# A change to a kernel

A Trainium2 kernel in Tile. Each change is traced through the code before it is run; then its result is given, and at the end why.

## The inputs

From the reference program:

~~~python
D_MODEL = 2048
BATCH = 1
SEQ = 256
DEPTH = 1
SSM_HEAD_DIM = 64
SSM_HEADS = D_MODEL // SSM_HEAD_DIM
D_SSM = SSM_HEADS * SSM_HEAD_DIM
SSM_GROUPS = 8
HEADS_PER_GROUP = SSM_HEADS // SSM_GROUPS
D_STATE = 128
CONV_WIDTH = 4
SSD_CHUNK = 128
D_XBC = D_SSM + 2 * SSM_GROUPS * D_STATE
ATT_HEAD_DIM = 128
ATT_HEADS = D_MODEL // ATT_HEAD_DIM
D_ATT = ATT_HEADS * ATT_HEAD_DIM
DILATION_PAIRS = ((128, 1), (512, 4), (2048, 16))
ATT_BLOCK = 128
D_MIX = D_SSM + D_ATT
IN_SPLITS = (D_SSM,
             D_SSM + D_XBC,
             D_SSM + D_XBC + SSM_HEADS,
             D_SSM + D_XBC + SSM_HEADS + D_ATT,
             D_SSM + D_XBC + SSM_HEADS + 2 * D_ATT)
D_IN_PROJ = D_SSM + D_XBC + SSM_HEADS + 3 * D_ATT
D_FF = 4 * D_MODEL
EPS = 1e-6
kernel_name = "hymba_ssd_dilated_swa_sqrelu"
_drawn_inputs = setup_inputs
def setup_inputs(seed: int = 0) -> dict:
    key = jax.random.key(seed)
    ks = jax.random.split(key, 16)
    L = DEPTH
    def gain(k, n):
        return 1.0 + 0.1 * jax.random.normal(k, (L, n), jnp.float32)
    dt0 = jnp.exp(jax.random.uniform(ks[5], (L, SSM_HEADS), jnp.float32,
                                     math.log(1e-3), math.log(1e-1)))
    dt_bias = dt0 + jnp.log(-jnp.expm1(-dt0))
    return {
        "x": jax.random.normal(ks[0], (BATCH, SEQ, D_MODEL), jnp.float32),
        "norm_mix_pre": gain(ks[1], D_MODEL),
        "w_in": jax.random.normal(ks[2], (L, D_MODEL, D_IN_PROJ), jnp.float32) * D_MODEL ** -0.5,
        "conv_w": jax.random.normal(ks[3], (L, CONV_WIDTH, D_XBC), jnp.float32) * CONV_WIDTH ** -0.5,
        "conv_b": 0.01 * jax.random.normal(ks[4], (L, D_XBC), jnp.float32),
        "dt_bias": dt_bias,
        "a_log": jnp.log(jax.random.uniform(ks[6], (L, SSM_HEADS), jnp.float32, 1.0, 16.0)),
        "d_skip": gain(ks[7], SSM_HEADS),
        "ssm_norm_w": gain(ks[8], D_SSM),
        "w_out": jax.random.normal(ks[9], (L, D_MIX, D_MODEL), jnp.float32) * D_MIX ** -0.5,
        "norm_mix_post": gain(ks[10], D_MODEL),
        "norm_mlp_pre": gain(ks[11], D_MODEL),
        "w_up": jax.random.normal(ks[12], (L, D_MODEL, D_FF), jnp.float32) * D_MODEL ** -0.5,
        "w_down": jax.random.normal(ks[13], (L, D_FF, D_MODEL), jnp.float32) * D_FF ** -0.5,
        "norm_mlp_post": gain(ks[14], D_MODEL),
    }
def setup_inputs(seed=0):
    import zlib
    import numpy as np
    out = dict(_drawn_inputs(seed))
    spreads = {}
    factors = {'conv_b': 5.587}
    for name, (base, spread) in spreads.items():
        noise = np.random.default_rng([zlib.crc32(name.encode()), seed]).standard_normal(out[name].shape)
        drawn = base * np.exp(spread * noise) if base else spread * noise
        out[name] = __import__('jax').numpy.asarray(drawn.astype(out[name].dtype))
    for name, factor in factors.items():
        out[name] = (out[name] * factor).astype(out[name].dtype)
    return out
~~~

## The kernel

This version passes the check below. Parts that the changes do not touch are left out, as marked.

~~~python
from collections import deque
from contextlib import ExitStack, contextmanager
import numpy as np
import concourse.bass as bass
import concourse.tile as tile
from concourse import mybir
from concourse._compat import with_exitstack
F32 = mybir.dt.float32
F32R = mybir.dt.float32r
BF16 = mybir.dt.bfloat16
AF = mybir.ActivationFunctionType
ALU = mybir.AluOpType
P = 128
S = 256
D = 2048
NT = S // P
NK = D // P
DSSM = 2048
NG = 8
HPG = 4
HD = 64
NST = 128
NH = 16
DH = 128
DFF = 8192
EPS = 1e-6
COL_Z = 0
COL_X = DSSM
COL_B = COL_X + DSSM
COL_C = COL_B + NG * NST
COL_DT = COL_C + NG * NST
COL_Q = COL_DT + 32
COL_K = COL_Q + NH * DH
COL_V = COL_K + NH * DH
NB = 512
KB = 2
EARLY = 5
MASKED = -1.0e30
PAIRS = ((128, 1), (512, 4), (2048, 16))
AHEAD = 1_000_000
BUFS = 5
RAWS = 4
LAG_DOWN = 3
WARM = 6
STAY = 4
SUMS = 10
FINE = 6
FIRST = 3
UP_SEVENS = (1, 3, 4, 6)
V_SEVENS = (1, 3, 5, 6)
QK_SEVENS = (1, 3, 5)
PAIRS_AHEAD = 4
# ... lines 53 to 58 left out
    two[32:64] = np.eye(32)
    def ln_count(q, k):
        d = q[:, None] - k[None, :]
        n = sum(((d >= 0) & (d <= w) & (d % r == 0)).astype(np.int64) for w, r in PAIRS)
        return np.where(n > 0, np.log(np.maximum(n, 1)), MASKED)
    m0 = ln_count(i, i)
    m1 = ln_count(P + i, np.arange(S))
    return np.concatenate([ident, triu, two, m0, m1], axis=1).astype(np.float32)
@with_exitstack
def hymba_layer(ctx: ExitStack, tc: tile.TileContext, x, norm_mix_pre, w_in, conv_w, conv_b, dt_bias, a_log,
                d_skip, ssm_norm_w, w_out, norm_mix_post, norm_mlp_pre, w_up, w_down, norm_mlp_post,
                consts, out):
    nc = tc.nc
    w_in, w_out, w_up, w_down = w_in[0], w_out[0], w_up[0], w_down[0]
    xt = x[0].rearrange("(t p) d -> p t d", p=P)
    ot = out[0].rearrange("(t p) d -> p t d", p=P)
    cp = ctx.enter_context(tc.tile_pool(name="cp", bufs=1))
    edge = ctx.enter_context(tc.tile_pool(name="edge", bufs=1, side="right"))
    edge.tile([P, 120], F32, name="edge_r")
    wp = ctx.enter_context(tc.tile_pool(name="wp", bufs=1))
    big = ctx.enter_context(tc.tile_pool(name="big", bufs=1))
    pacc = ctx.enter_context(tc.tile_pool(name="pacc", bufs=6, space=bass.MemoryType.PSUM))
    psm = ctx.enter_context(tc.tile_pool(name="psm", bufs=2, space=bass.MemoryType.PSUM))
    dram = ctx.enter_context(tc.tile_pool(name="dram", bufs=1, space=bass.MemoryType.DRAM))
    us = []
    def new_u():
        a, b, c = (big.tile([P, n, 2, S], F32R, name=name)
                   for n, name in ((SUMS, "ua"), (KB, "ub"), (NK - SUMS - KB, "uc")))
        us[:] = [(a, k) for k in range(SUMS)] + [(b, k) for k in range(KB)] + [(c, k) for k in range(NK - SUMS - KB)]
    def u(k):
        t, i = us[k]
        return t[:, i]
    new_u()
    sh = big.tile([P, NK, S], F32R, name="sh")
    sl = big.tile([P, NK, S], F32R, name="sl")
    att = {}
    def part(k):
        return (sh, sl, k) if k < NK else (att["h"], att["l"], k - NK)
    mid = ExitStack()
    fp = mid.enter_context(tc.tile_pool(name="fp", bufs=1))
    ident = cp.tile([P, P], F32, name="ident")
    cst = fp.tile([P, consts.shape[1] - P], F32, name="cst")
    triu = cst[:, 0:P]
    two = cst[:, P:P + 32]
    m0 = cst[:, P + 32:2 * P + 32]
    m1 = cst[:, 2 * P + 32:4 * P + 32]
    ones = cp.tile([P, P], F32, name="ones")
    half = cp.tile([P, 16], F32, name="half")
    cp.tile([P, 80], F32, name="edge_l")
    def bank():
        return pacc.tile([P, NB], F32, name="acc")
    def psmall():
        return psm.tile([P, NB], F32, name="ps")
    def rsqrt_mean(dst, sums, n):
        m = cp.tile(list(sums.shape), F32, name="rm", bufs=2)
        nc.vector.tensor_scalar(m, sums, 1.0 / n, EPS, op0=ALU.mult, op1=ALU.add)
        nc.gpsimd.tensor_tensor(dst, m, half[:, :sums.shape[1]], op=ALU.pow)
    def split(hi, lo, src, scale=None):
        if scale is None:
            return (nc.scalar.activation(hi, src, AF.Copy),
                    nc.vector.tensor_tensor(lo, src, hi.bitcast(F32), op=ALU.subtract))
        return (nc.scalar.activation(hi, src, AF.Copy, scale=scale),
                nc.vector.scalar_tensor_tensor(lo, src, scale, hi.bitcast(F32), op0=ALU.mult, op1=ALU.subtract))
    def fetch(src, k0, c0, step=KB, into=None, pair=None):
        raw = wp.tile([P, KB, NB], F32, name="raw", bufs=RAWS) if into is None else into
        if pair is not None:
            nc.sync.dma_start(raw[:, 0], pair)
            loaded[:] = [nc.sync.dma_start(raw[:, 1], src[(k0 + 1) * P:(k0 + 2) * P, c0:c0 + NB])]
            return raw
        for j in range(0, KB, step):
            rs = slice((k0 + j) * P, (k0 + j + step) * P)
            loaded[:] = [nc.sync.dma_start(raw[:, j:j + step], src[rs, c0:c0 + NB].rearrange("(k p) n -> p k n", p=P))]
        return raw
    loaded = []
    def tmp():
        if "own" in room:
            room["own"].rotate(1)
            return room["own"][0]
        return hp.tile([P, NB], F32, name="r", bufs=4)
    def sum_tile():
        return room["sum"] if "own" in room else hp.tile([P, KB, NB], F32, name="e")
    room = {}
    def in_place_of_u():
        a, b = big.tile([P, SUMS, 2, S], F32R, name="ua"), big.tile([P, KB, 2, S], F32R, name="ub")
        room["sums"] = [a[:, k] for k in range(SUMS)] + [b[:, k] for k in range(KB)]
        c = big.tile([P, NK - SUMS - KB, NB], F32, name="uc")
        room["raw"] = [c[:, k:k + KB] for k in range(0, NK - SUMS - KB, KB)]
        room["turn"] = -RAWS
        room["acts"] = part
        sums_of.clear()
    def tiles_of(t, columns):
        return [t[:, :, c0:c0 + NB] for c0 in columns]
    def beside_up(raws, turn):
        room["sums"] = [v[:, k:k + KB] for k in range(NK // 2, NK, KB) for v in (ah, al)]
        b = hp.tile([P, NT, NB], F32, name="hb")
        room["shared"] = [[b[:, t] for t in range(NT)],
                          [hp.tile([P, NB], F32, name="wpost", bufs=2) for _ in range(NT)]]
        room["raw"], room["turn"], room["acts"], room["chain"] = raws, turn, act_u, True
        sums_of.clear()
    def beside_down():
        a = hp.tile([P, 3 * KB, 2, S], F32R, name="ha")
        b = hp.tile([P, KB, 2, S], F32R, name="hb")
        room["sums"] = [a[:, k] for k in range(3 * KB)] + [b[:, k] for k in range(KB)]
        room["sums"] += [hp.tile([P, 2, S], F32R, name="wpost", bufs=2) for _ in range(2)]
        room["raw"], room["turn"], room["acts"] = [*tiles_of(mws[1], (0, NB))], 0, part
        sums_of.clear()
    def fetch_next(src, k0, c0, pair=None):
        turn = room["turn"]
        room["turn"] += 1
        n = turn % (RAWS + len(room["raw"])) - RAWS
        into = None if turn < 0 or n < 0 else room["raw"][n]
        with ExitStack() as order:
            for last in loaded if room.get("chain") else ():
                order.enter_context(tc.issue_after(last.ins))
            return fetch(src, k0, c0, into=into, pair=pair)
    def parts():
        return [wp.tile([P, KB, NB], F32R, name=n, bufs=BUFS) for n in ("hi", "lo")]
    def fetch_last(src, k0, c0):
        return fetch_next(src, k0, c0)
    product = {}
    behind = []
    line = {}
    @contextmanager
    def in_line():
        with ExitStack() as order:
            for last in line.values():
                order.enter_context(tc.issue_after(last.ins))
            yield
    def split_in_line(hi, lo, raw):
        with in_line():
            line["act"], line["dve"] = split(hi, lo, raw)
    def add_in_line(dst, a, b, op=ALU.add):
        with in_line():
            line["dve"] = nc.vector.tensor_tensor(dst, a, b, op=op)
    pairs = []
    w_v, w_ups, w_downs = w_in[:, COL_V:], [w_up[:, hf * 4096:] for hf in range(2)], [w_down, w_down[4096:]]
    orders = {}
    def order_of(ks, by_seven):
        return [(k, k in by_seven) for k in ks]
    def plan(name, src, n, order, by_seven):
        orders[name, n] = order_of(order, by_seven)
        pairs.extend((src, n * NB, k) for k in order if k in by_seven)
    def next_pair():
        if not pairs:
            return
        src, ca, k = pairs.pop(0)
        cb = slice(ca + NB, ca + 2 * NB)
        d = places[len(paired) % len(places)]
        if len(paired) < len(places):
            nc.gpsimd.dma_start(d[:, 0:1], sh[:, NK - 1, 0:1].bitcast(F32))
        nc.gpsimd.dma_start(d, src[k * KB * P:(k * KB + 1) * P, cb])
        nc.gpsimd.dma_start(d, src[(k * KB + 1) * P:(k * KB + 2) * P, cb], accum_op=ALU.add)
        paired.append((src, ca, k, d))
    paired = []
    places = [dram.tile([P, NB], F32, name=f"pair{i}") for i in range(PAIRS_AHEAD + 1)]
    def pair_of(src, ca, k):
        next_pair()
        s_, c_, k_, d = paired[turn_of["pair"]]
        assert (s_ is src) and (c_, k_) == (ca, k), (c_, k_, ca, k)
        turn_of["pair"] += 1
        return d
    turn_of = {"pair": 0}
    def weights(src, k0, c0, fetch=fetch):
        with tc.high_priority(offset=AHEAD):
            raw = fetch(src, k0, c0)
            hi, lo = parts()
            if fetch is fetch_next:
                split_in_line(hi, lo, raw)
                return hi, lo
            line.clear()
            with ExitStack() as order:
                while behind:
                    order.enter_context(tc.issue_after(behind.pop().ins))
                split(hi, lo, raw)
        return hi, lo
    waiting = deque()
    def pump(n=1):
        for _ in range(n):
            if waiting:
                work = waiting.popleft()
                if next(work, work) is not work:
                    waiting.append(work)
    def drain():
        while waiting:
            pump()
    def row_tile(dst, t, parts, k0, acts, begin, end):
        hi, lo = parts
        ts = slice(t * P, (t + 1) * P)
        for j in range(KB):
            a_h, a_l, r = acts(k0 * KB + j)
            nc.tensor.matmul(dst, a_h[:, r, ts], hi[:, j], start=begin and j == 0, stop=False)
            nc.tensor.matmul(dst, a_h[:, r, ts], lo[:, j], start=False, stop=False)
            product[t] = nc.tensor.matmul(dst, a_l[:, r, ts], hi[:, j], start=False, stop=end and j == KB - 1)
    def row_tiles(src, c0, ks, acc, acts, first=True, last=True, lag=0, at_end=None, pumps=1, fetch=fetch):
        held = {}
        n = len(ks)
        for i in range(n + lag):
            if i < n:
                held[i] = weights(src, ks[i] * KB, c0, fetch)
            for t, at in ((0, i), (1, i - lag)):
                if not 0 <= at < n:
                    continue
                row_tile(acc[t], t, held[at], ks[at], acts, first and at == 0, last and at == n - 1)
                if at == n - 1 and at_end:
                    at_end(t, acc[t])
            pump(pumps)
    def gemm_tokens(src, c0, acts, nk, lag=0, at_end=None, pumps=1):
        acc = [bank() for _ in range(NT)]
        row_tiles(src, c0, range(nk // KB), acc, acts, True, True, lag, at_end, pumps)
        return acc
    sums_of = {}
    def sums_of_acts(k):
        if k in sums_of:
            return sums_of[k]
        places = room["sums"][2 * len(sums_of):][:2]
        h_, l_, r = room["acts"](k * KB)
        with tc.high_priority(offset=AHEAD):
            a, c = (tmp().rearrange("p (i s) -> p i s", s=P) for _ in range(2))
            ah_, al_ = (v[:, r:r + KB].bitcast(F32).rearrange("p j (t s) -> p j t s", t=NT) for v in (h_, l_))
            nc.vector.tensor_tensor(a.rearrange("p (j t) s -> p j t s", t=NT), ah_, al_, op=ALU.add)
            nc.vector.tensor_tensor(c[:, 0:2], a[:, 0::3], a[:, 1:2].to_broadcast([P, 2, P]), op=ALU.subtract)
            nc.vector.tensor_tensor(c[:, 2], a[:, 0], c[:, 1], op=ALU.add)
            nc.vector.tensor_tensor(c[:, 3], a[:, 2], c[:, 2], op=ALU.subtract)
            ch, cl = (v.rearrange("p b (t s) -> p (b t) s", t=NT) for v in places)
            split(ch, cl, c)
        sums_of[k] = ch, cl
        return ch, cl
    def seven(src, ca, cb, k, acc, more, first, last):
        ch, cl = sums_of_acts(k)
        h_, l_, r = room["acts"](k * KB)
        with tc.high_priority(offset=AHEAD):
            raw_a = fetch_next(src, k * KB, ca)
# ... lines 291 to 305 left out
        def block(j, t):
            return tuple(v[:, r + j, t * P:(t + 1) * P] for v in (h_, l_))
        def summed(i):
            return ch[:, i], cl[:, i]
        for dst, (a_h, a_l), (hi, lo), j, own in (
# ... lines 311 to 316 left out
            nc.tensor.matmul(dst, a_l, hi[:, j], start=False, stop=own and last)
    def combine_new(dst, more):
        with tc.high_priority(offset=AHEAD):
            a, b = dst
            u = tmp()
            nc.scalar.activation(a[0], more[0], AF.Copy)
            nc.vector.tensor_tensor(u, a[0], more[2], op=ALU.subtract)
            nc.vector.tensor_tensor(a[1], more[3], u, op=ALU.add)
            nc.vector.tensor_tensor(b[0], more[1], u, op=ALU.add)
            nc.vector.tensor_tensor(b[1], more[3], b[0], op=ALU.add)
# ... lines 327 to 338 left out
    def unit(src, n, order, last, acc, more, combine, lag=0, at_end=(None, None), first=True, ending=None,
             ready=None):
        cols = n if isinstance(n, tuple) else (n * NB, (n + 1) * NB)
        sevens = [k for k, by_seven in order if by_seven]
        for i, (k, by_seven) in enumerate(order):
            if i + 1 < len(order) and order[i + 1][1]:
                sums_of_acts(order[i + 1][0])
            if by_seven:
                if k == sevens[0]:
                    drain()
                    if ready:
                        ready()
                seven(src, *cols, k, acc, more, k == sevens[0], k == sevens[-1])
            else:
                for b in range(2):
                    row_tiles(src, cols[b], [k], acc[b::2], room["acts"], first and i == 0, False,
                              fetch=fetch_next)
            if k == sevens[-1]:
                combine(more)
        for b in range(2):
            if b and ending:
                ended.append(ending(cols[b], last, acc))
            else:
                row_tiles(src, cols[b], last, acc[b::2], room["acts"], False, True, lag if b else 0, at_end[b],
                          fetch=fetch_last if b else fetch_next)
    def features():
        return [bank().rearrange("p (b s) -> p b s", b=2) for _ in range(4)]
    def products(acc, hi, lo, k0, order):
        for f, j in order:
            nc.tensor.matmul(acc[f], hi[:, j, f * P:(f + 1) * P], u(k0 + j), start=k0 + j == 0, stop=False,
                             skip_group_check=True)
        for f, j in order:
            nc.tensor.matmul(acc[f][:, 0], lo[:, j, f * P:(f + 1) * P], u(k0 + j)[:, 0], start=False,
                             stop=k0 + j == NK - 1, skip_group_check=True)
    def gemm_features(src, c0, begun=None, pumps=(1,)):
        acc = features()
        for k0 in range(0, NK, KB):
            hi, lo = weights(src, k0, c0) if k0 or begun is None else begun
            edges = k0 in (0, NK - KB)
            for fs in [(f,) for f in range(4)] if edges else [range(4)]:
                products(acc, hi, lo, k0, [(f, j) for f in fs for j in range(KB)])
            pump(pumps[k0 // KB % len(pumps)])
        return acc
    def added(dst, acc):
        with tc.high_priority(offset=AHEAD):
            for f, a in enumerate(acc):
                nc.scalar.activation(dst[:, f], a[:, 1], AF.Copy)
                nc.vector.tensor_tensor(dst[:, f], a[:, 0], dst[:, f], op=ALU.add)
    def act_u(k):
        t, i = us[k]
        return t[:, :, 0], t[:, :, 1], i
    sq1 = cp.tile([P, NT, 4], F32, name="sq1")
    rstd = cp.tile([P, NT], F32, name="rstd")
    par = cp.tile([P, P], F32, name="par")
    cw = fp.tile([P, 4, 32], F32, name="cw")
    bias_b = fp.tile([P, 32], F32, name="bias_b")
    a_b = fp.tile([P, 32], F32, name="a_b")
    skip_b = fp.tile([P, 32], F32, name="skip_b")
# ... lines 397 to 400 left out
    xp = xp_.enter_context(tc.tile_pool(name="xp", bufs=1, side="right", reuse_waits="tile"))
    xs0 = xp.tile([P, NT, D], F32, name="xs0")
    pre = xp.tile([16, P], F32, name="pre")
    rows = xp.tile([64, P], F32, name="rows")
    crow = xp.tile([P, P], F32, name="crow")
    def warm(n):
        p = psmall()
        for _ in range(n):
            nc.tensor.matmul(p[:, 0:P], ones, ones, start=True, stop=True)
    def load_x(k0):
        cs = slice(k0 * P, (k0 + KB) * P)
        nc.sync.dma_start(xs0[:, :, cs], xt[:, :, cs])
    def load_parameters():
        for r, src in enumerate((norm_mlp_pre, ssm_norm_w)):
            nc.sync.dma_start(rows[16 * r:16 * r + 16], src[0].rearrange("(k p) -> k p", p=P))
        nc.sync.dma_start(rows[32:64], conv_b[0].rearrange("(k p) -> k p", p=P))
        nc.sync.dma_start(crow, conv_w[0].rearrange("w (k p) -> (w k) p", p=P))
        nc.sync.dma_start(cst, consts[:, P:])
        for dst, src in ((bias_b, dt_bias), (a_b, a_log), (skip_b, d_skip)):
            nc.sync.dma_start(dst, src[0].partition_broadcast(P))
    def turn_parameters():
        q = psmall()
        nc.tensor.transpose(q[:, 0:64], rows, ident[0:64, 0:64])
        nc.tensor.transpose(q[:, P:2 * P], crow, ident)
        nc.vector.tensor_copy(par[:, 16:80], q[:, 0:64])
        nc.vector.tensor_copy(cw.rearrange("p a b -> p (a b)"), q[:, P:2 * P])
    spare = [bank() for _ in range(2)]
    def turn_x(k0):
        q = [psmall() for _ in range(KB)] if k0 % (2 * KB) else spare
        for f in range(KB):
            for t in range(NT):
                ks = slice((k0 + f) * P, (k0 + f + 1) * P)
                nc.tensor.transpose(q[f][:, t * P:(t + 1) * P], xs0[:, t, ks], ident)
        return q
    def split_x(k0, q, f):
        return split(u(k0 + f)[:, 0], u(k0 + f)[:, 1], q[f][:, :S], w_pre[:, k0 + f:k0 + f + 1])
    def squares(i):
        c, t = divmod(i, NT)
        junk = xp.tile([P, NB], BF16, name="junk", bufs=2)
        nc.scalar.activation(junk, xs0[:, t, c * NB:(c + 1) * NB], AF.Square, accum_out=sq1[:, t, c:c + 1])
    def first_block():
        acc = features()
        raws = {}
        def load(k0):
            raws[k0] = fetch(w_in, k0, COL_B, step=1 if k0 < FINE else KB)
        def part(k0, hi, lo, js):
            split(hi[:, js], lo[:, js], raws[k0][:, js])
        load_x(0)
# ... lines 449 to 456 left out
        hi, lo = parts()
        for f in range(KB):
            split_x(0, q, f)
            part(0, hi, lo, slice(f, f + 1))
        for k0 in range(0, NK, KB):
            k1, k2 = k0 + KB, k0 + 2 * KB
# ... lines 463 to 474 left out
            if k1 >= FINE:
                part(k1, hi, lo, slice(0, KB))
            for f in range(KB):
                behind[:] = split_x(k1, q, f)
                if k1 < FINE:
                    part(k1, hi, lo, slice(f, f + 1))
            if k0 >= 4:
                squares(k0 // KB - 2)
        return acc
    nc.scalar.activation(rstd, half[:, 0:NT], AF.Copy)
    with tc.high_priority(offset=2 * AHEAD), tc.manual_schedule():
# ... lines 486 to 493 left out
    sq = cp.tile([P, NT], F32, name="sq")
    nc.vector.tensor_reduce(sq, sq1, axis=mybir.AxisListType.X, op=ALU.add)
    rsqrt_mean(rstd, sq, D)
    def over_partitions(dst, col):
        p = psmall()
        for t in range(NT):
            dg = cp.tile([P, P], F32, name="dg", bufs=2)
            nc.vector.tensor_scalar(dg, ident, col[:, t:t + 1], None, op0=ALU.mult)
            nc.tensor.matmul(p[:, t * P:(t + 1) * P], ones, dg, start=True, stop=True)
        nc.vector.tensor_copy(dst, p[:, :S])
    rbc = cp.tile([P, S], F32, name="rbc")
    rbq = fp.tile([P, S], F32, name="rbq")
    mp = mid.enter_context(tc.tile_pool(name="mp", bufs=1))
    ssd = ExitStack()
    sp1 = ssd.enter_context(tc.tile_pool(name="sp1", bufs=1, side="right", reuse_waits="tile"))
    dt = fp.tile([P, NT, 32], F32, name="dt")
    dA = fp.tile([P, NT, 32], F32, name="dA")
    acs = fp.tile([P, NT, 32], F32, name="acs")
    eacs = fp.tile([P, 32], F32, name="eacs")
    toend = fp.tile([P, 32], F32, name="toend")
    acs_d = dram.tile([32, S], F32, name="acs_d")
    def steps():
        raw = sp1.tile([P, NK, 32], F32, name="raw_dt")
        nc.scalar.dma_start(raw, w_in[:, COL_DT:COL_DT + 32].rearrange("(k p) n -> p k n", p=P))
        wdt = sp1.tile([P, NK, 64], F32R, name="wdt")
        split(wdt[:, :, 0:32], wdt[:, :, 32:64], raw)
        yield
        yield
# ... lines 522 to 525 left out
        both = sp1.tile([64, S], F32, name="both")
# ... lines 527 to 531 left out
        y = sp1.tile([P, NT, 32], F32, name="dt_y")
# ... lines 533 to 535 left out
        e = sp1.tile([P, NT, 32], F32, name="dt_e")
        nc.vector.scalar_tensor_tensor(e, y, -1.0, y, op0=ALU.mult, op1=ALU.min)
        nc.scalar.activation(e, e, AF.Exp)
        r = sp1.tile([P, NT, 32], F32, name="dt_r")
        nc.vector.tensor_scalar(r, e, 2.0, None, op0=ALU.add)
        nc.vector.reciprocal(r, r)
        s = sp1.tile([P, NT, 32], F32, name="dt_s")
        nc.vector.tensor_mul(s, e, r)
        q = sp1.tile([P, NT, 32], F32, name="dt_q")
        nc.vector.tensor_mul(q, s, s)
        h = sp1.tile([P, NT, 32], F32, name="dt_h")
# ... lines 547 to 549 left out
        nc.vector.scalar_tensor_tensor(h, h, 2.0, s, op0=ALU.add, op1=ALU.mult)
        nc.vector.scalar_tensor_tensor(dt, y, 0.0, h, op0=ALU.max, op1=ALU.add)
        ea = sp1.tile([P, 32], F32, name="dt_a")
        nc.scalar.activation(ea, a_b, AF.Exp)
        yield
        for t in range(NT):
            nc.vector.scalar_tensor_tensor(dA[:, t], dt[:, t], -1.0, ea, op0=ALU.mult, op1=ALU.mult)
        yield
        yield
# ... lines 559 to 569 left out
        rowed = sp1.tile([32, S], F32, name="rowed")
        nc.vector.tensor_copy(rowed, p[:32, :S])
        nc.scalar.dma_start(acs_d, rowed)
    def conv_block(c0, ft0, acc=None):
        first = acc
        acc = acc or gemm_features(w_in, c0)
        dst = mp.tile([P, 4, S], F32, name="cT", bufs=5)
        for b in range(2):
            added(dst[:, 2 * b:2 * b + 2], acc[2 * b:2 * b + 2])
        if first:
            waiting.append(first_conv(dst, ft0))
        else:
            conv(dst, ft0)
        return dst
    def first_conv(dst, ft0):
        for _ in range(FIRST):
            yield
        over_partitions(rbc, rstd)
        nc.vector.tensor_scalar(rbq, rbc, DH ** -0.5, None, op0=ALU.mult)
        conv(dst, ft0)
    def conv(dst, ft0):
        for b in range(2):
            pad = sp1.tile([P, 2, S + 3], F32, name="pad", bufs=2)
# ... lines 593 to 603 left out
    def gate_block(c0):
        acc = gemm_tokens(w_in, c0, act_u, NK)
        dst = mp.tile([P, NT, NB], F32, name="tk", bufs=3)
        for t in range(NT):
            nc.scalar.activation(dst[:, t], acc[t], AF.Silu, scale=rstd[:, t:t + 1])
        return dst
    def ssd_group(sp, g, bT, cT, xT, z):
        hs = slice(HPG * g, HPG * (g + 1))
        bc = sp.tile([P, HPG, S], F32, name="bc")
# ... lines 613 to 618 left out
        cbm = sp.tile([P, NT, P], F32, name="cbm")
        nc.vector.tensor_tensor(cbm, p[:, :S].rearrange("p (c i) -> p c i", c=NT),
                                triu[:, None, :].to_broadcast([P, NT, P]), op=ALU.mult)
        bn = sp.tile([P, P], F32, name="bn")
# ... lines 623 to 627 left out
        xs = sp.tile([P, NT, HPG, HD], F32, name="xs")
        nc.scalar.activation(xs.rearrange("p c r d -> p c (r d)"), p, AF.Copy)
        xdt = sp.tile([P, NT, HPG, HD], F32, name="xdt")
        for c in range(NT):
            nc.vector.tensor_tensor(xdt[:, c], xs[:, c], dt[:, c, hs, None].to_broadcast([P, HPG, HD]), op=ALU.mult)
        xdd = sp.tile([P, HPG, HD], F32, name="xdd")
        nc.gpsimd.tensor_tensor(xdd, xdt[:, 0], toend[:, hs, None].to_broadcast([P, HPG, HD]), op=ALU.mult)
# ... lines 635 to 646 left out
        st = sp.tile([P, HPG * HD], F32, name="st")
# ... lines 648 to 650 left out
        yo = sp.tile([P, HPG, HD], F32, name="yo")
# ... lines 652 to 658 left out
        yg = sp.tile([P, NT, HPG * HD], F32, name="yg")
# ... lines 660 to 662 left out
        gs = sp.tile([P, NT], F32, name="gs")
        for c in range(NT):
            junk = sp.tile([P, HPG * HD], BF16, name="gj")
            nc.scalar.activation(junk, yg[:, c], AF.Square, accum_out=gs[:, c:c + 1])
        gr = sp.tile([P, NT], F32, name="gr")
# ... lines 668 to 680 left out
    sp = ssd.enter_context(tc.tile_pool(name="sp", bufs=2, side="right", reuse_waits="tile"))
# ... lines 682 to 693 left out
    def attention(ap, h, qT, kT, v):
# ... lines 695 to 702 left out
        for j, s in enumerate(pair):
            sm = ap.tile([P, 3 * P], F32, name="sm", bufs=4)
            mx = ap.tile([P, 2], F32, name="mx", bufs=4)
            den = ap.tile([P, 2], F32, name="den", bufs=4)
# ... lines 707 to 723 left out
        for j, p in enumerate(turned):
            pair[j] = ap.tile([P, 3 * P], F32, name="pT", bufs=4)
# ... lines 726 to 733 left out
    def queries(c0, scale, pumps=(1,)):
        acc = gemm_features(w_in, c0, pumps=pumps)
        dst = mp.tile([P, 4, S], F32, name="cT", bufs=5)
        for b in range(2):
            d = dst[:, 2 * b:2 * b + 2]
            added(d, acc[2 * b:2 * b + 2])
            nc.vector.tensor_tensor(d, d, scale[:, None, :].to_broadcast([P, 2, S]), op=ALU.mult)
        return dst
    def keys_too(hb, pumps=(1,)):
        return queries(COL_Q + hb * NB, rbq, pumps), queries(COL_K + hb * NB, rbc, pumps)
    def sums_ahead():
        for k in V_SEVENS:
            sums_of_acts(k)
            yield
    def place_of_sums():
        room["sum"] = mp.tile([P, 4, S], F32, name="cT", bufs=5).rearrange("p (k f) s -> p k (f s)", k=KB)
    def eight_banks():
        more = [psmall(), bank(), psmall(), bank()]
        return [bank() for _ in range(2 * NT)], more
    def turned_heads(t, dst, r, p, later):
        for _ in range(later):
            yield
        with tc.issue_after(product[0].ins), tc.issue_after(product[1].ins):
            for f in range(4):
                nc.tensor.transpose(p[:, f * P:(f + 1) * P], r[:, f * P:(f + 1) * P], ident)
        nc.scalar.activation(dst[:, :, t * P:(t + 1) * P], p.rearrange("p (f s) -> p f s", f=4), AF.Copy)
    def keys_by_tokens(hb, order, last, acc, more):
        room["own"] = deque(mp.tile([P, NT, NB], F32, name="tk", bufs=3)[:, t] for t in range(NT))
        if hb == 1:
            place_of_sums()
            rstq.append(mp.tile([P, NT], F32, name="rstq"))
            nc.vector.tensor_scalar(rstq[0], rstd, DH ** -0.5, None, op0=ALU.mult)
        rows, both = [], []
        def ready():
            if not more:
                more.extend(f() for f in (psmall, bank, psmall, bank))
            rows[:] = [mp.tile([P, NT, NB], F32, name="tk", bufs=3) for _ in range(2)]
            both[:] = [mp.tile([P, 4, S], F32, name="cT", bufs=5) for _ in range(2)]
        def end(b):
            def at_end(t, a):
                with tc.high_priority(offset=AHEAD):
                    v = rows[b][:, t]
                    nc.vector.tensor_tensor(v, a, v, op=ALU.subtract if b else ALU.add)
                    nc.scalar.activation(v, v, AF.Copy, scale=(rstd if b else rstq[0])[:, t:t + 1])
                waiting.append(turned_heads(t, both[b], v, a, 1 - b))
            return at_end
        unit(w_in, (COL_Q + hb * NB, COL_K + hb * NB), order_of(order, QK_SEVENS), last, acc, more,
             lambda x: combine_new([[v[:, t] for t in range(NT)] for v in rows], x), 0, (end(0), end(1)),
             ready=ready)
        return both
    rstq = []
    def two_values(vb, acc, more):
        room["own"] = deque(mp.tile([P, NT, NB], F32, name="tk", bufs=3)[:, t] for t in range(NT))
        if vb:
            place_of_sums()
        values = [mp.tile([P, NT, NB], F32, name="tk", bufs=3) for _ in range(2)]
        def end(b):
            def at_end(t, a):
                with tc.high_priority(offset=AHEAD):
                    v = values[b][:, t]
                    nc.vector.tensor_tensor(v, a, v, op=ALU.subtract if b else ALU.add)
                    nc.scalar.activation(v, v, AF.Copy, scale=rstd[:, t:t + 1])
            return at_end
        unit(w_v, vb, orders["v", vb], (7,), acc, more,
             lambda x: combine_new([[v[:, t] for t in range(NT)] for v in values], x), 0, (end(0), end(1)))
        return values
    def heads(hb, qT, kT, v):
        for j in (0, 2):
            waiting.append(attention(ap, 4 * hb + j, qT[:, j:j + 2], kT[:, j:j + 2],
                                     v[:, :, j * DH:(j + 2) * DH].rearrange("p t (j d) -> p t j d", j=2)))
# ... lines 804 to 806 left out
    bigr = ctx.enter_context(tc.tile_pool(name="bigr", bufs=1, side="right", reuse_waits="tile"))
    ah = att["h"] = bigr.tile([P, NK, S], F32R, name="ah")
    al = att["l"] = bigr.tile([P, NK, S], F32R, name="al")
    ap_ = ExitStack()
    ap = ap_.enter_context(tc.tile_pool(name="ap", bufs=2, side="right", reuse_waits="tile"))
    room["sums"] = [v[:, k:k + KB] for k in range(NK // 2, NK, KB) for v in (ah, al)]
    room["raw"], room["turn"], room["acts"] = [], 0, act_u
    waiting.append(sums_ahead())
    with tc.high_priority(offset=AHEAD):
# ... lines 816 to 831 left out
    ssq = cp.tile([P, NT, 4], F32, name="ssq")
    ssh = cp.tile([P, NT, 4], F32, name="ssh")
    rm = cp.tile([P, NT], F32, name="rmix")
    rmlp = cp.tile([P, NT], F32, name="rmlp")
    rff = cp.tile([P, NT], F32, name="rff")
    def inverse_root(dst, m):
        nc.scalar.activation(m, m, AF.Sqrt)
        nc.vector.reciprocal(dst, m)
    def sums_but_last(sums, t):
        some = cp.tile([P, 1], F32, name="some", bufs=4)
        nc.vector.tensor_reduce(some, sums[:, t, 0:3], axis=mybir.AxisListType.X, op=ALU.add)
        nc.vector.tensor_scalar(some, some, D * EPS, None, op0=ALU.add)
        return some
    def scale_of(dst, sums, some, t):
        m = cp.tile([P, 1], F32, name="mean", bufs=2)
        nc.vector.tensor_scalar(m, sums[:, t, 3:4], some, 1.0 / D, op0=ALU.add, op1=ALU.mult)
        nc.gpsimd.tensor_tensor(dst[:, t:t + 1], m, half[:, 0:1], op=ALU.pow)
    def columns(n):
        return slice(n * NB, (n + 1) * NB)
    def in_mw(n):
        return [[mw_at(t, columns(n + b)) for t in range(NT)] for b in range(2)]
    def combine_onto(n, more):
        with tc.high_priority(offset=AHEAD):
# ... lines 855 to 865 left out
    def mixed(n, t, acc):
        cs = columns(n)
        nc.vector.tensor_tensor(mw_at(t, cs), acc, mw_at(t, cs), op=ALU.subtract if n % 2 else ALU.add)
        junk = hp.tile([P, NB], F32, name="junk")
        nc.scalar.activation(junk, mw_at(t, cs), AF.Square, accum_out=ssq[:, t, n:n + 1])
        nc.vector.tensor_mul(mw_at(t, cs), mw_at(t, cs), wpost[n])
    def mix_to_up(c0, ks, acc):
        up = [bank() for _ in range(NT)]
        banks, turned = [], {}
        weighed = hp.tile([P, NT, NB], F32, name="e")
        room_w = big.tile([P, SUMS, 2, S], F32R, name="ua").rearrange("p k b s -> p k (b s)")
        def tile_of(src, k, c0, at=None):
            raw = fetch(src, k * KB, c0)
            hi, lo = parts() if at is None else (room_w[:, at + KB * i:at + KB * (i + 1)] for i in range(2))
            split(hi, lo, raw)
            return hi, lo
        def out(t, i):
            row_tile(acc[1 + 2 * t], t, o[i], ks[i], part, False, i == len(ks) - 1)
        def weigh(i):
            w[i] = tile_of(w_up, i % 8, i // 8 * NB)
        def rows(t, i):
            row_tile(up[t], t, w[i], i, act_u, i == 0, i == NK // KB - 1)
        def mix(t, n):
            m = mw_at(t, columns(n))
            nc.vector.tensor_tensor(m, acc[n - 2 + 2 * t], m, op=ALU.subtract if n % 2 else ALU.add)
        def mix_square(t, n):
            junk = hp.tile([P, NB], F32, name="junk")
            nc.scalar.activation(junk, mw_at(t, columns(n)), AF.Square, accum_out=ssq[:, t, n:n + 1])
        def weight(t, n):
            nc.vector.tensor_mul(mw_at(t, columns(n)) if n == 2 else weighed[:, t], mw_at(t, columns(n)), wpost[n])
        def add(t, n):
            cs = columns(n)
            nc.vector.scalar_tensor_tensor(of_h(t, cs), weighed[:, t] if n == 3 else mw_at(t, cs), rm[:, t:t + 1],
                                           of_h(t, cs), op0=ALU.mult, op1=ALU.add)
        def turn(t, n):
            if len(banks) < 3:
                banks.append([bank() if banks else psmall() for _ in range(2)])
            p = turned[t, n] = banks[len(turned) % 3]
            for f in range(4):
                k = 4 * n + f
                nc.tensor.transpose(p[f % 2][:, f // 2 * P:(f // 2 + 1) * P], of_h(t, slice(k * P, (k + 1) * P)), ident)
        def take(t, i):
            for k in (2 * i, 2 * i + 1):
                f = k % 4
                split(*(u(k)[:, b, t * P:(t + 1) * P] for b in range(2)),
                      turned[t, k // 4][f % 2][:, f // 2 * P:(f // 2 + 1) * P], w_mlp[:, k:k + 1])
        def square(t, n):
            junk = hp.tile([P, NB], F32, name="junk")
            nc.scalar.activation(junk, of_h(t, columns(n)), AF.Square, accum_out=ssh[:, t, n:n + 1])
        o, w = {}, {}
        with tc.high_priority(offset=AHEAD), tc.manual_schedule():
# ... lines 917 to 930 left out
            out(0, 3)
            mix(0, 3)
            weight(0, 2)
            weigh(0)
            out(1, 0)
            mix_square(0, 3)
            out(1, 1)
            scale_of(rm, ssq, first3[0], 0)
            weigh(1)
            add(0, 0)
            out(1, 2)
            add(0, 1)
            turn(0, 0)
            weigh(2)
            square(0, 0)
            out(1, 3)
            new_u()
            take(0, 0)
            square(0, 1)
            mix(1, 3)
            turn(0, 1)
            take(0, 1)
            take(0, 2)
            rows(0, 0)
            mix_square(1, 3)
            rows(0, 1)
            scale_of(rm, ssq, first3[1], 1)
            add(0, 2)
            take(0, 3)
            add(1, 0)
            weigh(3)
            square(0, 2)
            weight(1, 3)
            rows(0, 2)
            add(1, 1)
            square(1, 0)
            turn(1, 0)
            turn(0, 2)
            take(1, 0)
            rows(0, 3)
            take(0, 4)
            take(1, 1)
            turn(1, 1)
            rows(1, 0)
            square(1, 1)
            rows(1, 1)
            weight(1, 2)
            take(1, 2)
            add(1, 2)
            weigh(4)
            turn(1, 2)
            add(1, 3)
            take(0, 5)
            take(1, 3)
            rows(1, 2)
            rows(0, 4)
            turn(1, 3)
            square(1, 2)
            weight(0, 3)
            add(0, 3)
            take(1, 4)
            rows(1, 3)
            weigh(5)
            take(1, 5)
            weigh(6)
            turn(0, 3)
            rows(1, 4)
            rows(0, 5)
            take(1, 6)
            square(0, 3)
            weigh(7)
            take(0, 6)
            rows(1, 5)
            take(0, 7)
            square(1, 3)
            rows(1, 6)
            scale_of(rmlp, ssh, sums_but_last(ssh, 0), 0)
            rows(0, 6)
            weigh(8)
            take(1, 7)
            rows(0, 7)
            rows(1, 7)
            scale_of(rmlp, ssh, sums_but_last(ssh, 1), 1)
        for t in range(NT):
            waiting.append(first_hidden(t, up[t]))
        pump(NT)
        return w[8]
    in_place_of_u()
    acc = [bank() for _ in range(2 * NT)]
    for k in range(EARLY):
        for b in range(2):
            row_tiles(w_out, b * NB, [k], acc[b::2], part, k == 0, False, pumps=1,
                      fetch=fetch_next)
    assert not waiting
    ap_.close()
    nc.scalar.activation(cp.tile([P, 1], F32, name="mean", bufs=2), al[:, NK - 1, 0:1].bitcast(F32), AF.Sqrt, scale=0.0, bias=ones[:, 0:1])
    mid.close()
    hp = ctx.enter_context(tc.tile_pool(name="hp", bufs=1, reuse_waits="tile"))
    hs = []
    def new_h():
        hs[:] = [hp.tile([P, NT, n * NB], F32, name=name) for n, name in ((3, "ha"), (1, "hb"))]
    def of_h(t, cs):
        i, c0 = divmod(cs.start, 3 * NB)
        return hs[i][:, t, c0:c0 + cs.stop - cs.start]
    mws = [None, None]
    def new_mw(i, dt=F32):
        mws[i] = hp.tile([P, NT, D // 2], dt, name=f"mw{i}")
        return mws[i]
    def mw_at(t, cs):
        i, c0 = divmod(cs.start, D // 2)
        return mws[i][:, t, c0:c0 + cs.stop - cs.start]
    hp.tile([P, S], F32, name="edge_h")
    new_h()
    new_mw(0)
    new_mw(1)
    wpost = {}
    def load_wpost(src, n):
        wpost[n] = hp.tile([P, NB], F32, name="wpost", bufs=2)
        nc.scalar.dma_start(wpost[n], src[0][columns(n)].partition_broadcast(P))
    for n in range(2):
        load_wpost(norm_mix_post, n)
    nc.scalar.dma_start(hs[0], xt[:, :, :3 * NB])
    nc.scalar.dma_start(hs[1], xt[:, :, 3 * NB:])
    more = [psmall(), bank(), psmall(), bank()]
    def whole(n):
        def at_end(t, a):
            with tc.high_priority(offset=2 * AHEAD):
                mixed(n, t, a)
        return at_end
    unit(w_out, 0, orders["out", 0], (14, 15), acc, more,
         lambda x: combine_new(in_mw(0), x), 0, (whole(0), whole(1)), first=False)
    for n in (2, 3):
        load_wpost(norm_mix_post, n)
    acc, more = more, acc
    first3 = {}
    ended = []
    def hidden(k, r):
        nc.scalar.activation(r, r, AF.Square)
        d_h, d_l, i = part(k)
        split(d_h[:, i:i + 2], d_l[:, i:i + 2], r)
    def first_hidden(t, acc):
        ts = slice(t * P, (t + 1) * P)
        r = hp.tile([P, NB], F32, name="r", bufs=4)
        nc.vector.tensor_scalar(r, acc, 0.0, rmlp[:, t:t + 1], op0=ALU.max, op1=ALU.mult)
        nc.scalar.activation(r, r, AF.Square)
        yield
        p = psmall()
        for f in range(4):
            nc.tensor.transpose(p[:, f * P:(f + 1) * P], r[:, f * P:(f + 1) * P], ident)
        split(sh[:, 0:4, ts], sl[:, 0:4, ts], p.rearrange("p (f s) -> p f s", f=4))
    unit(w_out, 2, orders["out", 2], (11, 13, 14, 15), acc, more,
         lambda x: combine_new(in_mw(2), x), ending=mix_to_up)
    begun = ended.pop()
    over_partitions(rbc, rmlp)
    h_d = dram.tile([P, NT, D], F32, name="h_d")
    def finish(t, acc):
        with tc.high_priority(offset=(1 + t) * AHEAD):
            cs = columns(3)
            m, some = (cp.tile([P, 1], F32, name="mean", bufs=2) for _ in range(2))
            nc.vector.tensor_scalar(some, first3[t], 1.0 / D, None, op0=ALU.mult)
            nc.vector.tensor_add(mw_at(t, cs), acc, mw_at(t, cs))
            junk = hp.tile([P, NB], F32, name="junk")
            nc.vector.tensor_tensor_reduce(junk, mw_at(t, cs), mw_at(t, cs), 1.0 / D, some, ALU.mult, ALU.add, m)
            inverse_root(rff[:, t:t + 1], m)
            nc.vector.tensor_mul(mw_at(t, cs), mw_at(t, cs), wpost[3])
            if t:
                p = psmall()
                with tc.issue_after(product[t].ins):
                    nc.tensor.matmul(p, ident, of_h(t, columns(0)), start=True, stop=False)
                dg = cp.tile([P, P], F32, name="dg", bufs=2)
                nc.scalar.activation(dg, ident, AF.Copy, scale=rff[:, t:t + 1])
                nc.tensor.matmul(p, dg, mw_at(t, columns(0)), start=False, stop=True)
                o = tmp()
                nc.scalar.activation(o, p, AF.Copy)
                nc.scalar.dma_start(ot[:, t, columns(0)], o)
            pieces = (slice(512, 768), slice(768, 1024), slice(1024, 1536), slice(1536, 2048))
            for n, cs in enumerate(pieces if t else (columns(0), *pieces)):
                nc.vector.scalar_tensor_tensor(of_h(t, cs), mw_at(t, cs), rff[:, t:t + 1], of_h(t, cs),
                                               op0=ALU.mult, op1=ALU.add)
                (nc.sync if t else (nc.sync, nc.scalar)[n % 2]).dma_start(ot[:, t, cs], of_h(t, cs))
    def onto(n):
        def at_end(t, acc):
            m = mw_at(t, columns(n))
            nc.vector.tensor_tensor(m, acc, m, op=ALU.subtract if n % 2 else ALU.add)
        return at_end
    def copies(dst, src, step):
        for n in range(4):
            for t in range(NT):
                with tc.issue_after((line.get("act") or product[1]).ins):
                    nc.scalar.dma_start(dst(t, columns(n)), src(t, columns(n)))
                if (n * NT + t + 1) % step == 0:
                    yield
    def out_of_place():
        yield from copies(in_dram, of_h, 4)
        beside_up([*(v for m in mws for v in tiles_of(m, (0, NB)))], -2 * RAWS)
        for k in UP_SEVENS:
            sums_of_acts(k)
            yield
    def in_dram(t, cs):
        return h_d[:, t, cs]
    def up_end(fb, b):
        def at_end(t, acc):
            with tc.high_priority(offset=AHEAD):
                r = tmp() if t else hp.tile([P, NB], F32, name="junk")
                nc.vector.tensor_tensor(r, acc, room["shared"][b][t], op=ALU.subtract if b else ALU.add)
                nc.scalar.activation(r, r, AF.Relu, scale=rmlp[:, t:t + 1])
                nc.scalar.activation(r, r, AF.Square)
            waiting.append(turned(t, 4 * fb, r, acc, 1 - b))
        return at_end
    def turned(t, k, r, p, later):
        for _ in range(later):
            yield
        ts = slice(t * P, (t + 1) * P)
        with tc.high_priority(offset=AHEAD):
            with tc.issue_after(product[0].ins), tc.issue_after(product[1].ins):
                for f in range(4):
                    nc.tensor.transpose(p[:, f * P:(f + 1) * P], r[:, f * P:(f + 1) * P], ident)
            d_h, d_l, i = part(k)
            split(d_h[:, i:i + 4, ts], d_l[:, i:i + 4, ts], p.rearrange("p (f s) -> p f s", f=4))
    waiting.appendleft(out_of_place())
    acc = gemm_features(w_up, NB, begun)
    for b in range(2):
        r = hp.tile([P, 2, S], F32, name="r", bufs=4)
        added(r, acc[2 * b:2 * b + 2])
        nc.vector.scalar_tensor_tensor(r, r, 0.0, rbc[:, None, :].to_broadcast([P, 2, S]), op0=ALU.max, op1=ALU.mult)
        hidden(4 + 2 * b, r)
    drain()
    acc, more = [bank() for _ in range(2 * NT)], [psmall(), bank(), psmall(), bank()]
    for hf in range(2):
        if hf:
            a = hp.tile([P, 3 * KB, NB], F32, name="ha")
            beside_up([*(a[:, k:k + KB] for k in range(0, 3 * KB, KB))], 0)
        for fb in range(0 if hf else 2, 8, 2):
            unit(w_ups[hf], fb, orders[("up", hf), fb], (7,), acc, more,
                 lambda x: combine_new(room["shared"], x), 0, (up_end(fb, 0), up_end(fb + 1, 1)))
            acc, more = more, acc
        if hf == 0:
            beside_down()
            unit(w_down, 0, orders[("down", 0), 0], (14, 15), acc, more,
                 lambda x: combine_new(in_mw(0), x), 0, (onto(0), onto(1)))
            room["raw"], room["turn"] = [], 0
            m = new_mw(1, F32R)
            room["sums"] += [m[:, t, c0:c0 + NB].rearrange("p (b s) -> p b s", b=2) for c0 in (0, NB) for t in range(NT)]
            unit(w_down, 2, orders[("down", 0), 2], (12, 14, 15), more, acc,
                 lambda x: (new_mw(1), combine_new(in_mw(2), x)), 0, (onto(2), onto(3)))
    new_h()
    room["chain"] = False
    def complete(n):
        def at_end(t, acc):
            m = mw_at(t, columns(n))
            nc.vector.tensor_add(m, acc, m)
            junk = hp.tile([P, NB], F32, name="junk")
            nc.scalar.activation(junk, m, AF.Square, accum_out=ssq[:, t, n:n + 1])
            nc.vector.tensor_mul(m, m, wpost[n])
            if n == 2:
                first3[t] = sums_but_last(ssq, t)
        return at_end
    in_place_of_u()
    for n in range(2):
        load_wpost(norm_mlp_post, n)
    unit(w_downs[1], 0, orders[("down", 1), 0], (14, 15), acc, more,
         lambda x: combine_onto(0, x), 0, (complete(0), complete(1)))
    for n in (2, 3):
        load_wpost(norm_mlp_post, n)
    waiting.append(copies(of_h, in_dram, 1))
    unit(w_downs[1], 2, orders[("down", 1), 2], (10, 12, 14, 15), more, acc,
         lambda x: combine_onto(2, x), LAG_DOWN, (complete(2), finish))
_INS = ['x', 'norm_mix_pre', 'w_in', 'conv_w', 'conv_b', 'dt_bias', 'a_log', 'd_skip', 'ssm_norm_w', 'w_out',
        'norm_mix_post', 'norm_mlp_pre', 'w_up', 'w_down', 'norm_mlp_post']
def kernel(**inputs):
    import concourse.bacc as _bacc
    from concourse.bass_utils import run_bass_kernel_spmd as _run
    nc = _bacc.Bacc("TRN2", target_bir_lowering=False, num_devices=1)
    given = {name: np.ascontiguousarray(inputs[name]) for name in _INS}
    given["consts"] = constants()
    arrays, args = {}, []
    for name, a in given.items():
        arrays[f"in_{name}_dram"] = a
        args.append(nc.dram_tensor(f"in_{name}_dram", a.shape, mybir.dt.from_np(a.dtype), kind="ExternalInput").ap())
    args.append(nc.dram_tensor("out_0_dram", (1, S, D), F32, kind="ExternalOutput").ap())
    with tile.TileContext(nc) as tc:
        hymba_layer(tc, *args)
    r = _run(nc, [arrays], core_ids=[0])
    return r.results[0]["out_0_dram"]
~~~

## The check

Each version is built for the chip and then run in the instruction-level simulator with its race detector on. The run must end, and the outputs must be finite and agree with the reference within bounds. A version can fail by a data race, a semaphore race, a deadlock, NaN or inf, wrong values, a read of memory that it has not written, or a refusal by the build. The simulator fills memory that was never written with NaN and refuses most reads of bytes that still belong to an earlier tile. Tile gives a tile its slot at its first write; tiles of one tag take their slots in the order in which the code first writes them, while other ready work may be reordered; a deadlock over slots is found when the kernel is built.

## Change 1, to the kernel above

~~~diff
--- before.py
+++ after.py
@@ -160,7 +160,7 @@
         b = hp.tile([P, KB, 2, S], F32R, name="hb")
         room["sums"] = [a[:, k] for k in range(3 * KB)] + [b[:, k] for k in range(KB)]
         room["sums"] += [hp.tile([P, 2, S], F32R, name="wpost", bufs=2) for _ in range(2)]
-        room["raw"], room["turn"], room["acts"] = [*tiles_of(mws[1], (0, NB))], 0, part
+        room["raw"], room["turn"], room["acts"] = [mws[1], mws[2]], 0, part
         sums_of.clear()
     def fetch_next(src, k0, c0, pair=None):
         turn = room["turn"]
@@ -1032,17 +1032,18 @@
     def of_h(t, cs):
         i, c0 = divmod(cs.start, 3 * NB)
         return hs[i][:, t, c0:c0 + cs.stop - cs.start]
-    mws = [None, None]
+    mws = {}
     def new_mw(i, dt=F32):
-        mws[i] = hp.tile([P, NT, D // 2], dt, name=f"mw{i}")
+        mws[i] = hp.tile([P, NT, NB if i else 2 * NB], dt, name=f"mw{i}")
         return mws[i]
     def mw_at(t, cs):
-        i, c0 = divmod(cs.start, D // 2)
+        i = max(0, cs.start // NB - 1)
+        c0 = cs.start - (i + 1) * NB if i else cs.start
         return mws[i][:, t, c0:c0 + cs.stop - cs.start]
     hp.tile([P, S], F32, name="edge_h")
     new_h()
-    new_mw(0)
-    new_mw(1)
+    for i in range(3):
+        new_mw(i)
     wpost = {}
     def load_wpost(src, n):
         wpost[n] = hp.tile([P, NB], F32, name="wpost", bufs=2)
@@ -1122,7 +1123,7 @@
                     yield
     def out_of_place():
         yield from copies(in_dram, of_h, 4)
-        beside_up([*(v for m in mws for v in tiles_of(m, (0, NB)))], -2 * RAWS)
+        beside_up([*tiles_of(mws[0], (0, NB)), mws[1], mws[2]], -2 * RAWS)
         for k in UP_SEVENS:
             sums_of_acts(k)
             yield
@@ -1147,6 +1148,11 @@
                     nc.tensor.transpose(p[:, f * P:(f + 1) * P], r[:, f * P:(f + 1) * P], ident)
             d_h, d_l, i = part(k)
             split(d_h[:, i:i + 4, ts], d_l[:, i:i + 4, ts], p.rearrange("p (f s) -> p f s", f=4))
+    def onto_new_mw(more):
+        room["raw"], room["turn"] = [], 0
+        new_mw(1)
+        new_mw(2)
+        combine_new(in_mw(2), more)
     waiting.appendleft(out_of_place())
     acc = gemm_features(w_up, NB, begun)
     for b in range(2):
@@ -1168,11 +1174,10 @@
             beside_down()
             unit(w_down, 0, orders[("down", 0), 0], (14, 15), acc, more,
                  lambda x: combine_new(in_mw(0), x), 0, (onto(0), onto(1)))
-            room["raw"], room["turn"] = [], 0
-            m = new_mw(1, F32R)
-            room["sums"] += [m[:, t, c0:c0 + NB].rearrange("p (b s) -> p b s", b=2) for c0 in (0, NB) for t in range(NT)]
+            room["raw"], room["turn"] = [new_mw(2)], 0
+            room["sums"] += [v.rearrange("p (b s) -> p b s", b=2) for v in (new_mw(1, F32R)[:, t] for t in range(NT))]
             unit(w_down, 2, orders[("down", 0), 2], (12, 14, 15), more, acc,
-                 lambda x: (new_mw(1), combine_new(in_mw(2), x)), 0, (onto(2), onto(3)))
+                 onto_new_mw, 0, (onto(2), onto(3)))
     new_h()
     room["chain"] = False
     def complete(n):
~~~

### Trace

1. The hunks, in order.
- `beside_down`: the raw list becomes the whole tiles `mws[1]`, `mws[2]`.
- `mws` becomes a dict. `mw0` stays [128, 2, 1024]. `mw1` shrinks to [128, 2, 512], and tag `mw2` of that shape is new. `mw_at` is re-indexed.
- `out_of_place`: the raw list becomes two halves of `mws[0]`, then `mws[1]`, `mws[2]`.
- New `onto_new_mw`: empties `room["raw"]`, makes new `mw1` and `mw2` tiles, calls `combine_new`.
- Second down unit of `hf == 0`: a new `mw2` tile is a raw place, and `room["sums"]` gains two places from a new F32R `mw1` instead of four.

2. `mw_at` by hand, `i = max(0, cs.start // NB - 1)`.
- start 0: i 0, c0 0. start 512: i 0, c0 512.
- start 1024: i 1, c0 = 1024 − 1024 = 0. start 1536: i 2, c0 = 1536 − 1536 = 0.
- `finish` pieces: 512:768 gives mw0[512:768], 768:1024 gives mw0[768:1024], 1024:1536 fills mw1, 1536:2048 fills mw2.
No printed slice crosses a tile edge. `combine_onto` is partly left out.

3. Space and shapes. Before: 8192 + 8192 bytes per partition. After: 8192 + 4096 + 4096, the same 16384. A raw place must be [P, KB, NB] = [128, 2, 512] F32, and `mws[1]`, `mws[2]` are [P, NT, NB] with NT = 2. `raw[:, 0]`, `raw[:, 1]` and `raw[:, j:j + step]` fit. `new_mw(2)` defaults to F32, so the `nc.sync` load does not cast; the Trainium skill (DMA: Bandwidth & Descriptors) allows casts only from GpSimd. The sum places are [128, 512] F32R viewed as [128, 2, 256], and `rearrange("p b (t s) -> p (b t) s")` gives [128, 4, 128], matching `c`.

4. First writers of the first `mw1`, `mw2`. `combine_new(in_mw(2), x)` writes `a[0]`, `a[1]` (mw1, t = 0, 1) and `b[0]`, `b[1]` (mw2) before `mix(t, n)` reads them. All 4096 bytes of each are covered. Their later use as raw places in `beside_up` and `beside_down` is on the same tile objects, four and two entries as before, and Tile tracks those accesses per tile.

5. The generator expression: is `new_mw(1, F32R)` called once or per t? In `(new_mw(1, F32R)[:, t] for t in range(NT))` only `range(NT)` is evaluated at creation. The element runs on every trip.
- t = 0: tile A, tag `mw1`, view A[:, 0].
- t = 1: tile B, tag `mw1`, view B[:, 1].
The old line bound `m = new_mw(1, F32R)` once. Pool `hp` has `bufs=1` and `new_mw` passes no `bufs`, so A and B share one slot of 4096 bytes.

6. Are A and B ever written? `beside_down` gives 6 + 2 + 2 = 10 places, indices 0 to 9, and clears `sums_of`. `places = room["sums"][2 * len(sums_of):][:2]` hands out two per new k. `sums_of` is not cleared between the two down units, so ten places serve five distinct k. The sixth distinct k takes indices 10 and 11, which are A[:, 0] as `ch` and B[:, 1] as `cl`.
The `plan` calls for ("down", 0) are left out, so the count of distinct k is not printed. The printed lines bound it: the passing code adds four places here, and the change keeps two while turning the other 4096 bytes into a raw place.
- Five or fewer: A and B are never written and take no slot.
- Six: A and B are both used.
- Seven: `places` is empty for the seventh k and `ch, cl = (...)` fails to unpack, after the sixth was traced.
Keeping two places points to six.

7. The sixth k, followed through. `split(ch, cl, c)` without scale emits:
- `nc.scalar.activation(hi, src, AF.Copy)`: first write of A, which takes the `mw1` slot once the first `mw1` tile has no readers left.
- `nc.vector.tensor_tensor(lo, src, hi.bitcast(F32), op=ALU.subtract)`: first write of B, reading A.
B gets the slot only when A is released, and A is released after all its accessors. One accessor of A is this subtraction, the instruction that needs B's slot. It waits for itself. The printed matmul of `seven`, `nc.tensor.matmul(dst, a_l, hi[:, j], ...)`, reads B through `summed(i)` and so stands behind it. No schedule frees the slot, and a deadlock over slots is found when the kernel is built.

8. The new raw tile R = `new_mw(2)`. `n = turn % (RAWS + 1) - RAWS` gives −4, −3, −2, −1, 0 for turns 0 to 4, so turns 4, 9, 14 and so on load into R and the others into the `raw` tag. R's first write waits for readers of the first `mw2` tile, among them splits of the previous down unit, which are all traced earlier and do not depend on R. Reloads at turn 9 wait for the split of turn 4 by tile tracking. Each load writes both k rows before the split reads them.

9. `onto_new_mw`. It runs at `k == sevens[-1]`, after `seven` has fetched. It sets `room["raw"] = []`, so `n = turn % 4 - 4` is negative and the last row tiles (12, 14, 15) never use R. Fetches for non-seven k after the last seven also avoid R. The new `mw2` is first written by `b[0] = more[1] + u`, which waits for R's release. R's readers are all traced before, so this wait ends. The new `mw1` is first written by `nc.scalar.activation(a[0], more[0], AF.Copy)` and needs B released; B's readers are the `seven` matmuls, also earlier. `onto(2)`, `onto(3)` call `mw_at` at run of `at_end`, after the dict holds the new tiles. Tag write order for `mw2` is first tile, R, new tile, as coded.

10. After that, `hf == 1` uses `ha` for raws and the first sums in `ah`, `al`. `complete(n)` and `finish` read mw0, mw1, mw2, with the indices of step 2.

11. Weighing. Indexing, shapes, space and the R tile close. The open fault is two live tiles A and B on the single `mw1` slot, with one instruction reading A and first-writing B. It is independent of schedule and is reached once a sixth distinct k asks for sums, which the added places exist to serve. The alternatives are a pass if only five k occur, or a build error if seven occur. The forecast is a slot deadlock reported at build.

Verdict before the run: it deadlocks (chance of passing: 7 in 100).

### Result

The version deadlocked.

~~~text
DeadlockException: Deadlock detected!
Tile uc_11920 (needed by I-12122, InstDMACopy from kernel.py::130) is waiting for a slot of tag 'uc' (without tag= or offset=, a tile's tag is its name) of pool 'big' (bufs=1); all of that tag's slots are held by uc_7348.
Tile mw1_9716 (needed by I-10145, InstTensorTensor from kernel.py::119) is waiting for a slot of tag 'mw1' (without tag= or offset=, a tile's tag is its name) of pool 'hp' (bufs=1); all of that tag's slots are held by mw1_9715.
Tile hi_10369 (needed by I-10371, InstActivation from kernel.py::118) is waiting for a slot of tag 'hi' (without tag= or offset=, a tile's tag is its name) of pool 'wp' (bufs=5); all of that tag's slots are held by hi_10198, hi_10202, hi_10259, hi_10333, hi_10351.
Tile raw_10439 (needed by I-10440, InstDMACopy from kernel.py::125) is waiting for a slot of tag 'raw' (without tag= or offset=, a tile's tag is its name) of pool 'wp' (bufs=4); all of that tag's slots are held by raw_10367, raw_10399, raw_10417, raw_10435.
If the tiles on a line above must be live at the same time, raise bufs= for their tag or give some of them another tag.
  line 1216, in kernel: with tile.TileContext(nc) as tc:
~~~

## Trying a fix

Steps 5 to 7 found this fault: `mw1_9715` is tile A, `mw1_9716` is tile B, and I-10145, an InstTensorTensor, is the subtraction in `split`. The repair has to call `new_mw(1, F32R)` once, so that both views share one tile.

~~~diff
--- before.py
+++ after.py
@@ -1176,5 +1176,6 @@
                  lambda x: combine_new(in_mw(0), x), 0, (onto(0), onto(1)))
             room["raw"], room["turn"] = [new_mw(2)], 0
-            room["sums"] += [v.rearrange("p (b s) -> p b s", b=2) for v in (new_mw(1, F32R)[:, t] for t in range(NT))]
+            m = new_mw(1, F32R)
+            room["sums"] += [m[:, t].rearrange("p (b s) -> p b s", b=2) for t in range(NT)]
             unit(w_down, 2, orders[("down", 0), 2], (12, 14, 15), more, acc,
                  onto_new_mw, 0, (onto(2), onto(3)))
~~~

With one tile, the two views fill disjoint halves of a single `mw1` slot, and the subtraction no longer waits for its own release. The build got as far as looking for slots, so no seventh distinct k ran out of places. The remaining risks are the wait of the new `mw2` raw tile for the old one, the release of both before `onto_new_mw` writes, and the left-out lines of `combine_onto`. All printed waits point backwards, so a pass is likely. Chance of passing: 84 in 100.

The patched version passed the check.

The pass confirms that one `mw1` tile holding both views removes the slot deadlock, and that the twelve places are enough for the six distinct k. The patch cures the fault with no added order and gives up no part of the change. The raw tile and `onto_new_mw` passed with the rest but were not run alone; `combine_onto` stays partly left out, and the patched version was not run on a chip.

## Why change 1 failed

The deciding rule comes from the check as stated: a tile gets its slot at its first write. A one-slot tag can therefore not serve an instruction that reads one of its tiles while first-writing another, since the slot is freed only after that read. Before the change, binding `m` once protected these lines: all the added places were views of one tile in one slot.

On a chip. The build stops while the instructions are being ordered, so no program exists and nothing reaches a chip.

The trace in hindsight. Steps 5 and 7 decided it, and both hold. Step 6 rested on the left-out `plan` calls and took six distinct k as the likely count. The message settles that the sixth is reached, and since tracing, where a seventh would have failed to unpack, went on to the scheduler, it also rules out a seventh. Step 9's "B's readers are the `seven` matmuls" leaned on partly left-out lines, as did step 2 for `combine_onto`. The pass of the patched version shows, in the simulator, that the raw tile and `onto_new_mw` of steps 8 and 9 bring no second fault that the check finds.

To carry over. When a change moves a tile allocation into a comprehension, generator or loop, count how many times the allocating call runs, and compare the number of those tiles that must be live at once with `bufs` of their tag; more calls than slots are safe where each tile is released before the next needs its slot. An instruction that reads one tile of a one-slot tag while first-writing another tile of that tag can never get its slot.
